# A change to a kernel

A Trainium2 kernel in raw Bass. Each change is traced through the code before it is run; then its result is given, and at the end why.

## The inputs

From the reference program:

~~~python
D_MODEL = 1024
BATCH = 1
SEQ = 1024
DEPTH = 1
GRID_W = 64
CTX_LEN = 256
H_A = 8
KV_A = 2
G_A = H_A // KV_A
DH_A = 64
WINDOW = 128
BLOCK = 128
BAND = BLOCK + 2 * WINDOW
H_B = 8
NOPE_B = 64
ROPE_B = 32
V_B = 64
Q_RANK = 384
KV_RANK = 256
MLA_SCALE = (NOPE_B + ROPE_B) ** -0.5
W_QA = H_A * DH_A
W_KA = KV_A * DH_A
W_VA = KV_A * DH_A
IN_WIDTHS = (W_QA, W_KA, W_VA, Q_RANK, KV_RANK, ROPE_B)
IN_DIM = sum(IN_WIDTHS)
SPLIT_POINTS = tuple(int(v) for v in np.cumsum(IN_WIDTHS)[:-1])
MIX_DIM = H_A * DH_A + H_B * V_B
N_EXPERTS = 16
CAP_FACTOR = 2
D_FF = 512
ROPE_BASE = 10000.0
EPS = 1e-6
CHUNK = 64
GDN_HEADS = 4
GDN_DK = 128
GDN_DV = 128
GDN_CONV = 4
ATT_HEADS = 8
ATT_DH = 64
ATT_BAND = 9
REL_CLIP = 128
D_FF_2 = 2816
FFN_CONV = 3
KEY_A = GDN_HEADS * GDN_DK
VAL_A = GDN_HEADS * GDN_DV
WIDTH_B = ATT_HEADS * ATT_DH
IN_SIZES = (KEY_A, KEY_A, VAL_A, VAL_A, GDN_HEADS, GDN_HEADS,
            WIDTH_B, WIDTH_B, WIDTH_B, D_MODEL, D_MODEL)
D_IN = sum(IN_SIZES)
def setup_inputs(seed=0):
    out = dict(first_inputs(seed))
    for name, value in second_inputs(seed + 1).items():
        if name != "x":
            out[name + "_2"] = value
    return out
def setup_inputs(seed=0):
    import zlib
    import numpy as np
    out = dict(_drawn_inputs(seed))
    spreads = {}
    factors = {'ctx': 2.696,
     'b_mod': 6.66,
     'norm_attn': 8.0,
     'norm_ffn': 6.896,
     'sink': 8.0,
     'q_norm': 8.0,
     'kv_norm': 8.0,
     'w_q_up': 2.856,
     'norm_mix_w_2': 4.714,
     'gdn_norm_w_2': 7.558,
     'norm_ffn_w_2': 13.36,
     'conv_ffn_b_2': 14.256,
     'norm_final_w_2': 7.48,
     'rel_bias_2': 3.419}
    for name, (base, spread) in spreads.items():
        noise = np.random.default_rng([zlib.crc32(name.encode()), seed]).standard_normal(out[name].shape)
        drawn = base * np.exp(spread * noise) if base else spread * noise
        out[name] = __import__('jax').numpy.asarray(drawn.astype(out[name].dtype))
    for name, factor in factors.items():
        out[name] = (out[name] * factor).astype(out[name].dtype)
    return out
~~~

## The kernel

This version passes the check below. Parts that the changes do not touch are left out, as marked.

~~~python
import numpy as np
import concourse.bass as bass
from concourse import mybir
F32 = mybir.dt.float32
BF16 = mybir.dt.bfloat16
U32 = mybir.dt.uint32
I32 = mybir.dt.int32
ALU = mybir.AluOpType
ACT = mybir.ActivationFunctionType
AX = mybir.AxisListType
P = 128
D = 1024
KD = D // P
SEQ, CTX = 1024, 256
NT, NC = SEQ // P, CTX // P
NK = NT + NC
BANK = 512
EPS = 1e-6
NEG = -1e30
# ... lines 20 to 28 left out
GH, GDK = 4, 128
CHUNK = 64
HS, DS = 8, 64
LEAD = 512
FF2 = 2816
NF2 = FF2 // P
class Chain:
    def __init__(self, eng, sem):
        self.eng, self.sem, self.n = eng, sem, 0
# ... lines 38 to 45 left out
class Core:
# ... lines 47 to 52 left out
    def sem(self, name):
        self.mine.append(self.nc.alloc_semaphore(name))
        return self.mine[-1]
    def kept_sem(self, name):
        return self.nc.alloc_semaphore(name)
# ... lines 58 to 61 left out
    def area(self, name, at, *shape, dtype=F32, parts=P):
        n = int(np.prod(shape)) * (2 if dtype == BF16 else 4) // 4
        assert at + n <= self.words, (name, at, n, self.words)
        return self.nc.alloc_sbuf_tensor_at(name, [parts, *shape], dtype, offset=self.base + 4 * at)
    def bank(self, b, n=BANK):
        return self.ps[:, BANK * b:BANK * b + n]
# ... lines 68 to 72 left out
        def _(pe):
            for i, (pieces, target, _, _) in enumerate(groups):
                if i >= 8:
                    pe.wait_ge((by_act, by_dve)[i % 2], (i - 8) // 2 + 1)
                for j, piece in enumerate(pieces):
                    m = target.shape[0]
                    last = nc.tensor.transpose(c.ps[0:m, BANK * (i % 8) + P * j:BANK * (i % 8) + P * j + P],
                                               piece, ident[:, :])
                last.then_inc(tp, 1)
        @block.scalar
        def _(act):
            for i in range(0, len(groups), 2):
                pieces, target, scale, shift = groups[i]
                act.wait_ge(tp, i + 1)
                src = c.ps[0:target.shape[0], BANK * (i % 8):BANK * (i % 8) + P * len(pieces)]
                nc.scalar.activation(target, src, ACT.Identity, scale=1.0 if scale is None else scale,
                                     bias=0.0 if shift is None else shift).then_inc(by_act, 1)
# ... lines 90 to 102 left out
def norm_tokens(c, name, x, xn, n, eps, junk, stat, before=None, arrived=None, turn=1):
# ... lines 104 to 109 left out
        def _(act):
            for t in range(n):
                if arrived is not None:
                    act.wait_ge(arrived[t], 16 * turn)
                if t:
                    act.wait_ge(sq, t)
                nc.scalar.activation(junk[:, :], x[:, t, :], ACT.Square, scale=D ** -0.5,
                                     accum_out=stat[:, 0, t:t + 1]).then_inc(sq, 1)
            act.wait_ge(sq, n)
            nc.scalar.activation(stat[:, 1, 0:n], stat[:, 0, 0:n], ACT.Sqrt, bias=eps[:, 0:1]).then_inc(sd, 1)
        @block.vector
        def _(dve):
            step = Chain(dve, link)
            dve.wait_ge(sd, 1)
            step(nc.vector.reciprocal(stat[:, 2, 0:n], stat[:, 1, 0:n]))
            for t in range(n):
                nc.vector.tensor_scalar(xn[:, t, :], x[:, t, :], stat[:, 2, t:t + 1], None, ALU.mult)
# ... lines 127 to 129 left out
    silu, spread, col, row, read, link = (c.sem(f"mod_{s}") for s in
                                          ("silu", "spread", "columns", "rows", "read", "link"))
    k.tile_in = [c.kept_sem(f"tile_in{t}") for t in range(NK)]
# ... lines 133 to 149 left out
        def _(act):
            act.wait_ge(cin, 16)
            nc.scalar.activation(k.silu_c[:, :, :], k.cond[:, :, :], ACT.Silu).then_inc(silu, 1)
# ... lines 153 to 187 left out
def project_in(c, k, d):
    nc = c.nc
    mm, vec, copied, sq, scaled, sd, rs, link, turn = (c.sem(f"in_{s}") for s in
                                                       ("product", "rotated", "copied", "squares", "scaled", "root", "recip", "banks", "link"))
    SET = 4 * BANK
    with nc.Block(no_gpsimd_drain=True) as block:
# ... lines 194 to 242 left out
        def _(act):
            n_sq = 0
            for t in range(NK):
# ... lines 246 to 257 left out
                for a, n, s in parts:
                    if n_sq:
                        act.wait_ge(sq, n_sq)
                    nc.scalar.activation(k.junk[:, 0:n], raw[:, a:a + n], ACT.Square,
                                         scale=n ** -0.5, accum_out=k.lstat[:, 0, t, s:s + 1]).then_inc(sq, 1)
                    n_sq += 1
                act.wait_ge(sq, n_sq)
                nc.scalar.activation(k.lstat[:, 1, t, 0:len(parts)], k.lstat[:, 0, t, 0:len(parts)], ACT.Sqrt,
                                     bias=k.eps[:, 0:1]).then_inc(sd, 1)
# ... lines 267 to 271 left out
def project_up(c, k, d, which):
    nc = c.nc
    mm, act_done, vec, kr, link = (c.sem(f"up{which}_{s}") for s in ("product", "copied", "rotated", "shared", "link"))
# ... lines 275 to 292 left out
        def _(act):
            for t in range(n):
                act.wait_ge(mm, t + 1)
                base = (t % 4) * 2 * BANK
                if which == "q":
                    nc.scalar.activation(k.b_tok[:, t, :, :], c.ps[:, base:base + 768].rearrange("p (h e) -> p h e", h=HB),
                                         ACT.Identity).then_inc(act_done, 1)
                else:
                    nc.scalar.activation(k.v_b[:, t, :], c.ps[:, base + 512:base + 1024], ACT.Identity).then_inc(act_done, 1)
# ... lines 302 to 328 left out
            def _(pool):
                src = k.kr_key[:, :, :].unsqueeze(2).to_broadcast([P, NK, HB, ROPE])
                for t in range(n):
                    nc.gpsimd.tensor_copy(k.b_tok[:, t, :, NOPE:QKB], src[:, t]).then_inc(kr, 1)
                pool.wait_ge(kr, n)
# ... lines 334 to 336 left out
        self.masks, self.sink, self.bias = masks, sink, bias
        self.tiles = len(values[0])
def attend_pairs(c, k, name, pairs, bufs, bias_in=None, before=None):
    nc = c.nc
    scored, apart, negmax, exped, sunk, turned, out_act, out_dve, rowed, mixed, spread, scaled, link = (
# ... lines 342 to 373 left out
    def product(v):
# ... lines 375 to 382 left out
    with nc.Block(no_gpsimd_drain=True) as block:
# ... lines 384 to 450 left out
        def _(dve):
            step = Chain(dve, link)
            for s in range(-1, n + 1):
                u = s + 1
                if u < n:
# ... lines 456 to 464 left out
                    else:
# ... lines 466 to 470 left out
                        for e in range(2):
                            step.put(nc.vector.tensor_tensor_reduce(out=pre[:, u % 2, e, 0:m], in0=scores(u, e, 0, m), in1=pair.bias[e],
                                                                    scale=1.0, scalar=NEG, op0=ALU.add, op1=ALU.max,
                                                                    accum_out=st[:, 0, e:e + 1]))
# ... lines 475 to 513 left out
def attend_latent(c, k, name, heads, bufs, before=None):
    nc = c.nc
    scored, negmax, exped, turned, out_act, out_dve, rowed, mixed, spread, scaled, link = (
# ... lines 517 to 528 left out
    def product(p):
# ... lines 530 to 543 left out
    with nc.Block(no_gpsimd_drain=True) as block:
# ... lines 545 to 629 left out
        def _(act):
            for s in range(-1, n):
# ... lines 632 to 637 left out
                if u < n:
# ... lines 639 to 642 left out
                    nc.scalar.activation(prob[:, u % 2, :], scores(u), ACT.Exp, bias=st[:, 0, u % 2:u % 2 + 1],
                                         accum_out=st[:, 1, u % 2:u % 2 + 1]).then_inc(exped, 1)
# ... lines 645 to 647 left out
def mix_out(c, k, name, aT, w, w_in_sem, gate, turn, x, out, before=None):
    nc = c.nc
    mm, read, link = (c.sem(f"{name}_{s}") for s in ("product", "read", "link"))
    with nc.Block(no_gpsimd_drain=True) as block:
# ... lines 652 to 666 left out
        def _(dve):
            for t in range(NT):
                dve.wait_ge(k.tile_in[t], 16 * turn)
                for half in range(2):
                    i = 2 * t + half
                    cols = slice(BANK * half, BANK * half + BANK)
# ... lines 673 to 690 left out
    k.w_in = c.area("w_in", F + 20480, KD, W_IN)
    k.junk = c.area("junk", F + 32000, D)
# ... lines 693 to 792 left out
def route(c, k, d):
    nc = c.nc
    logits, shifted, exped, soft, turned, idx, final, link, stored, zeroed = (
        c.sem(f"route_{s}") for s in ("logits", "shifted", "exped", "softmax", "turned", "indices", "final", "link", "xn_stored", "zeroed"))
    scratch = k.route
    aff, affT, vals, idxs, idxf, cols = scratch
    with nc.Block(no_gpsimd_drain=True) as block:
        @block.sync
        def _(sp):
            for t in range(NT):
                sp.dma_start(k.xn_dram[P * t:P * t + P, :], k.xn[:, t, :]).then_inc(stored, 16)
            sp.wait_ge(zeroed, 1)
            sp.dma_start(k.y_dram.rearrange("(t p) n -> p t n", p=P), k.zero[:, :].unsqueeze(1).to_broadcast([P, NT, D])).then_inc(stored, 16)
            sp.wait_ge(stored, 16 * (NT + 1))
# ... lines 807 to 822 left out
        def _(act):
            act.wait_ge(shifted, 1)
            nc.scalar.activation(aff[:, :, :], aff[:, :, :], ACT.Exp).then_inc(exped, 1)
# ... lines 826 to 851 left out
def experts(c, k, d):
# ... lines 853 to 857 left out
    with nc.Block(no_gpsimd_drain=True) as block:
# ... lines 859 to 957 left out
        def _(act):
            def turned(e, slot):
                act.wait_ge(s["x_turned"], e + 1)
                for q in range(4, 8):
                    last = nc.scalar.activation(xT[:, slot, q, :], c.ps[:, P * q:P * q + P], ACT.Identity,
                                                scale=k.scale_f[:, q:q + 1], bias=k.mod[:, 16 + q, 0:1])
# ... lines 964 to 967 left out
            def result(e, slot):
# ... lines 969 to 990 left out
        def _(dve):
# ... lines 992 to 1000 left out
            def result(e, slot):
# ... lines 1002 to 1016 left out
def add_experts(c, k, d):
    nc = c.nc
    link = c.sem("moe_add")
    with nc.Block(no_gpsimd_drain=True) as block:
        @block.sync
        def _(sp):
            for t in range(NT):
                sp.dma_start(k.xn[:, t, :], k.y_dram[P * t:P * t + P, :]).then_inc(k.tile_in[t], 16)
            sp.dma_start(k.norm_rows[:, :], d["norm_final"]).then_inc(k.norm_rows_in, 16)
        @block.vector
        def _(dve):
            step = Chain(dve, link)
            for t in range(NT):
                dve.wait_ge(k.tile_in[t], 16 * 3)
                step(nc.vector.tensor_tensor(k.xn[:, t, :], k.xn[:, t, :], k.gate_f[:, :], ALU.mult))
                nc.vector.tensor_tensor(k.x1[:, t, :], k.x1[:, t, :], k.xn[:, t, :], ALU.add)
def scale_rows(c, k, x, n, weights, arrived, count=16):
    nc = c.nc
    with nc.Block(no_gpsimd_drain=True) as block:
        @block.vector
        def _(dve):
            dve.wait_ge(arrived, count)
            for t in range(n):
                nc.vector.tensor_tensor(x[:, t, :], x[:, t, :], weights[:, :], ALU.mult)
def first_experts(c, k, d):
# ... lines 1042 to 1044 left out
    k.junk = c.area("junk_f", F + 24576, D)
# ... lines 1046 to 1054 left out
    k.router_in, k.norm_rows_in = c.sem("router_in"), c.kept_sem("norm_rows_in")
# ... lines 1056 to 1079 left out
def feature_rows(c, k, name, w, w_dram, n, hT, out, taps=None, acc=None, scale=None):
    nc = c.nc
    w_in = [c.sem(f"{name}_w_in{i}") for i in range(4)]
    mm, tapped, read, out_done = (c.sem(f"{name}_{s}") for s in ("product", "tapped", "read", "out"))
    K = 4
# ... lines 1085 to 1087 left out
    with nc.Block(no_gpsimd_drain=True) as block:
        @block.sync
        def _(sp):
            for slot in range(4):
                sp.dma_start(w[:, slot, :, :], w_dram[slot]).then_inc(w_in[slot], 16)
            with sp.Fori(1, n // 4) as i:
                for slot in range(4):
                    sp.wait_ge(mm, i * 4 + (slot - 3))
                    sp.dma_start(w[:, slot, :, :], w_dram[i * 4 + slot]).then_inc(w_in[slot], 16)
        @block.tensor
        def _(pe):
            with pe.Fori(0, n // 4) as i:
                for slot in range(4):
                    pe.wait_ge(w_in[slot], i * 16 + 16)
                    pe.wait_ge(read, i * 4 + (slot + 1))
                    for half in range(2):
                        for q in range(KD):
                            last = nc.tensor.matmul(both(slot)[:, BANK * half:BANK * half + BANK], w[:, slot, q, :],
                                                    hT[:, q, BANK * half:BANK * half + BANK], start=q == 0, stop=q == KD - 1)
                    last.then_inc(mm, 1)
        if taps is None:
            @block.scalar
            def _(act):
                act.sem_inc(read, 4)
                with act.Fori(0, n // 4) as i:
                    for slot in range(4):
                        act.wait_ge(mm, i * 4 + (slot + 1))
                        nc.scalar.activation(flat[:, bass.ds((i * 4 + slot) * SEQ, SEQ)], both(slot), ACT.Identity,
                                             scale=scale[:, bass.ds(i * 4 + slot, 1)]).then_inc(read, 1)
        else:
            @block.scalar
            def _(act):
                with act.Fori(0, n // 4) as i:
                    for slot in range(4):
                        f = i * 4 + slot
                        act.wait_ge(mm, f + 1)
                        nc.scalar.activation(acc[:, slot % 2, :], both(slot), ACT.Identity,
                                             scale=taps[:, bass.ds(f * K + (K - 1), 1)]).then_inc(tapped, 1)
                        act.wait_ge(out_done, f * (K - 1) + (K - 1))
                        nc.scalar.activation(flat[:, bass.ds(f * SEQ, SEQ)], acc[:, slot % 2, :], ACT.Silu)
            @block.vector
            def _(dve):
                dve.sem_inc(read, 4)
                with dve.Fori(0, n // 4) as i:
                    for slot in range(4):
                        f = i * 4 + slot
                        dve.wait_ge(tapped, f + 1)
                        for j in range(1, K):
                            if j > 1:
                                dve.wait_ge(out_done, f * (K - 1) + (j - 1))
                            nc.vector.scalar_tensor_tensor(acc[:, slot % 2, j:SEQ], both(slot)[:, 0:SEQ - j],
                                                           taps[:, bass.ds(f * K + (K - 1 - j), 1)], acc[:, slot % 2, j:SEQ],
                                                           ALU.mult, ALU.add).then_inc(out_done, 1)
                        dve.wait_ge(out_done, f * (K - 1) + (K - 1))
                        dve.sem_inc(read, 1)
def token_rows(c, k, name, hT, w, w_sem, width, finish):
    nc = c.nc
    mm, read = c.sem(f"{name}_product"), c.sem(f"{name}_read")
    with nc.Block(no_gpsimd_drain=True) as block:
        @block.tensor
        def _(pe):
            pe.wait_ge(w_sem, 16)
            for t in range(NT):
                if t >= 4:
                    pe.wait_ge(read, t - 3)
# ... lines 1153 to 1157 left out
                last.then_inc(mm, 1)
        @block.scalar
        def _(act):
            for t in range(NT):
                act.wait_ge(mm, t + 1)
                finish(act, t, c.ps[:, 2 * BANK * (t % 4):2 * BANK * (t % 4) + width]).then_inc(read, 1)
def unit_rows(c, k, qkT, n, sq, root):
    nc = c.nc
    squared, summed, rooted, link, scaled = (c.sem(f"unit_{s}") for s in ("squared", "summed", "rooted", "link", "scaled"))
    with nc.Block(no_gpsimd_drain=True) as block:
        @block.scalar
        def _(act):
            def root_of(f):
                act.wait_ge(summed, f + 1)
                if f >= 2:
                    act.wait_ge(scaled, f - 1)
                s = float(GDK) if f < GH else 1.0
                nc.scalar.activation(root[:, f % 2, :], c.ps[:, SEQ * (f % 4):SEQ * (f % 4) + SEQ], ACT.Sqrt, scale=s,
                                     bias=(k.eps_q if f < GH else k.eps)[:, 0:1]).then_inc(rooted, 1)
            for f in range(n):
                if f >= 2:
                    act.wait_ge(summed, f - 1)
                nc.scalar.activation(sq[:, f % 2, :], qkT[:, f, :], ACT.Square).then_inc(squared, 1)
# ... lines 1181 to 1184 left out
        def _(pe):
            for f in range(n):
                pe.wait_ge(squared, f + 1)
                if f >= 4:
                    pe.wait_ge(rooted, f - 3)
                for half in range(2):
                    at = SEQ * (f % 4) + BANK * half
                    last = nc.tensor.matmul(c.ps[:, at:at + BANK], k.ones[:, :], sq[:, f % 2, BANK * half:BANK * half + BANK],
                                            start=True, stop=True)
                last.then_inc(summed, 1)
        @block.vector
        def _(dve):
            step = Chain(dve, link)
            for f in range(n):
                dve.wait_ge(rooted, f + 1)
                step(nc.vector.reciprocal(root[:, f % 2, :], root[:, f % 2, :]))
                nc.vector.tensor_tensor(qkT[:, f, :], qkT[:, f, :], root[:, f % 2, :], ALU.mult).then_inc(scaled, 1)
def delta_gates(c, k, ba):
    nc = c.nc
    a1, e1, l1, g1, s1, r1, link, x1 = (c.sem(f"gates_{s}") for s in ("linear", "exp", "log", "gate", "sums", "read", "link", "decays"))
    G = k.gates
    T = NT * GH
    with nc.Block(no_gpsimd_drain=True) as block:
        @block.vector
        def _(dve):
# ... lines 1210 to 1228 left out
            nc.vector.tensor_tensor(G[:, 7, :], c.ps[:, T:2 * T], G[:, 2, :], ALU.add).then_inc(r1, 1)
# ... lines 1230 to 1234 left out
        def _(act):
# ... lines 1236 to 1241 left out
            nc.scalar.activation(G[:, 8, :], G[:, 8, :], ACT.Ln, bias=k.ones[:, 0:1]).then_inc(l1, 1)
# ... lines 1243 to 1247 left out
        def _(pe):
            pe.wait_ge(g1, 1)
            for i, lhsT in enumerate((k.tri, k.same, k.first_half, k.second_half)):
                last = nc.tensor.matmul(c.ps[:, T * i:T * i + T], lhsT[:, :], G[:, 1, :], start=True, stop=True)
            last.then_inc(s1, 1)
# ... lines 1253 to 1258 left out
        def _(dve):
            for t in range(NT):
                nc.vector.tensor_tensor(kb[:, t], ktok[:, t], v(0, t), ALU.mult)
                nc.vector.tensor_tensor(vtok[:, t], vtok[:, t], v(0, t), ALU.mult)
# ... lines 1263 to 1268 left out
        def _(dve):
            for t in range(NT):
                nc.vector.tensor_tensor(kb[:, t], ktok[:, t], v(5, t), ALU.mult).then_inc(link, 1)
                dve.wait_ge(link, t + 1)
                nc.vector.tensor_tensor(ktok[:, t], ktok[:, t], v(4, t), ALU.mult)
def delta_inverse(c, k, qT, kT, kbT, kbg, vb, PT, UV, WT, w):
    nc = c.nc
    spread, made, exps, at, masked, one, base, t1, t1_out, z, sub, fin, uv_out, wt_out = (
        c.sem(f"inv_{s}") for s in ("spread", "made", "decay", "rows", "masked", "first", "base", "t1", "t1_out", "z", "sub", "final", "uv_out", "wt_out"))
    gtri, E, LT, Lm, U, X, T = w
    LV = 6
    def bank(t, b):
        return c.bank(4 * (t % 2) + b)
# ... lines 1282 to 1286 left out
    with nc.Block(no_gpsimd_drain=True) as block:
        @block.gpsimd
        def _(pool):
            for t in range(NT):
                pool.wait_ge(at, 2 * t + 1)
                if t >= 2:
                    pool.wait_ge(fin, t - 1)
                for l in range(LV):
                    nc.gpsimd.tensor_tensor(hd(Lm[:, t % 2, l, :]), hd(LT[:, t % 2, :]),
                                            k.level[:, l, :].unsqueeze(1).to_broadcast([P, GH, P]), ALU.mult).then_inc(masked, 1)
            pool.wait_ge(masked, LV * NT)
        @block.tensor
        def _(pe):
            for pair in pairs:
                for t in pair:
# ... lines 1302 to 1311 left out
                    last.then_inc(made, 1)
                for t in pair:
# ... lines 1314 to 1317 left out
                    last.then_inc(one, 1)
# ... lines 1319 to 1349 left out
        def _(act):
            for pair in pairs:
                for t in pair:
                    act.wait_ge(made, t + 1)
                    if t >= 2:
                        act.wait_ge(at, 2 * (t - 1))
                    for h in range(GH):
                        last = nc.scalar.activation(E[:, t % 2, P * h:P * h + P], bank(t, 0)[:, P * h:P * h + P], ACT.Exp,
                                                    bias=k.gates[:, 2, GH * t + h:GH * t + h + 1])
# ... lines 1359 to 1367 left out
        def _(dve):
            for pair in pairs:
                for t in pair:
                    if t >= 2:
                        dve.wait_ge(made, t - 1)
# ... lines 1373 to 1382 left out
                for t in pair:
                    dve.wait_ge(one, t + 1)
                    nc.vector.tensor_tensor(hd(X[:, t % 2, :]), wide, hd(bank(t, 3)), ALU.subtract)
                    nc.vector.tensor_tensor(hd(U[:, t % 2, :]), wide, hd(Lm[:, t % 2, 0, :]), ALU.subtract).then_inc(base, 1)
                for l in range(1, LV):
                    for t in pair:
# ... lines 1389 to 1391 left out
                        nc.vector.tensor_tensor(U[:, t % 2, :], U[:, t % 2, :], bank(t, 1), ALU.subtract).then_inc(sub, 1)
# ... lines 1393 to 1395 left out
def delta_scan(c, k, qT, kd, PT, UV, WT, S, Sg, Us, o, tq):
    nc = c.nc
    ws, us, ku, st, sg, ot, link, qs = (c.sem(f"scan_{s}") for s in ("ws", "u", "ku", "state", "decayed", "out", "link", "qs"))
    N = SEQ // CHUNK
    with nc.Block(no_gpsimd_drain=True) as block:
# ... lines 1401 to 1424 left out
        def _(pool):
            for n in range(N):
                t, r = n // 2, n % 2
                pool.wait_ge(st, n + 1)
                if n:
                    pool.wait_ge(ku, n)
                d = k.chunk_decay[:, r, GH * t:GH * t + GH].unsqueeze(2).to_broadcast([P, GH, P])
                nc.gpsimd.tensor_tensor(Sg[:, :].rearrange("p (h n) -> p h n", h=GH), S[:, :].rearrange("p (h n) -> p h n", h=GH), d,
                                        ALU.mult).then_inc(sg, 1)
        @block.vector
        def _(dve):
            hd = lambda x: x.rearrange("p (h n) -> p h n", h=GH)
            nc.vector.memset(S[:, :], 0.0).then_inc(st, 1)
            for n in range(N):
# ... lines 1439 to 1441 left out
                nc.vector.tensor_tensor(hd(Us[rows, :]), UV[rows, t], hd(c.ps[rows, 0:BANK]), ALU.subtract).then_inc(us, 1)
# ... lines 1443 to 1447 left out
                nc.vector.tensor_tensor(S[:, :], Sg[:, :], c.bank(2), ALU.add).then_inc(st, 1)
                dve.wait_ge(link, n + 1)
                dve.wait_ge(ot, 2 * n + 1)
                nc.vector.tensor_tensor(o[rows, t], hd(tq[rows, :]), hd(c.ps[rows, 3 * BANK:4 * BANK]), ALU.add).then_inc(ot, 1)
def gated_norm(c, k, o, z, tmp, cols):
    nc = c.nc
    sums, rooted, link = (c.sem(f"gnorm_{s}") for s in ("sums", "root", "link"))
    T = NT * GH
    with nc.Block(no_gpsimd_drain=True) as block:
        @block.vector
        def _(dve):
# ... lines 1459 to 1464 left out
            dve.sem_inc(sums, 1)
            dve.wait_ge(rooted, 1)
# ... lines 1467 to 1471 left out
        def _(act):
            act.wait_ge(sums, 1)
            nc.scalar.activation(cols[:, 1, :], cols[:, 0, :], ACT.Sqrt, scale=1.0 / GDK, bias=k.eps[:, 0:1]).then_inc(rooted, 1)
def mix_branches(c, k, d, hT, aT, bT, wg, wa, wb, sig):
    nc = c.nc
    mm, sg, mul, out_s = (c.sem(f"branch_{s}") for s in ("product", "sigmoid", "scaled", "out"))
    with nc.Block(no_gpsimd_drain=True) as block:
        @block.sync
        def _(sp):
            for dst, src, s in k.branch_loads:
                sp.dma_start(dst, src).then_inc(s, 16)
        @block.tensor
        def _(pe):
            for s in k.branch_in:
                pe.wait_ge(s, 16)
            for t in range(NT):
                for half in range(2):
# ... lines 1489 to 1491 left out
                    cols = slice(BANK * half, BANK * half + BANK)
# ... lines 1493 to 1495 left out
                    last.then_inc(mm, 1)
        @block.scalar
        def _(act):
            for i in range(2 * NT):
                act.wait_ge(mm, i + 1)
                if i >= 2:
                    act.wait_ge(out_s, i - 1)
                nc.scalar.activation(sig[:, i % 2, :], c.ps[:, 4 * BANK * (i % 2):4 * BANK * (i % 2) + 2 * BANK], ACT.Sigmoid).then_inc(sg, 1)
        @block.vector
        def _(dve):
            for t in range(NT):
                for half in range(2):
                    i = 2 * t + half
                    dve.wait_ge(sg, i + 1)
                    for b in range(2):
                        at = BANK * (4 * half + 2 + b)
                        nc.vector.tensor_tensor(sig[:, half, BANK * b:BANK * b + BANK], sig[:, half, BANK * b:BANK * b + BANK],
                                                c.ps[:, at:at + BANK], ALU.mult).then_inc(mul, 1)
                dve.wait_ge(mul, 4 * (t + 1))
                for half in range(2):
                    v = lambda b: sig[:, half, BANK * b:BANK * b + BANK].rearrange("p (q n) -> p q n", q=4)
                    nc.vector.tensor_tensor(hT[:, 4 * half:4 * half + 4, P * t:P * t + P], v(0), v(1), ALU.add).then_inc(out_s, 1)
def ffn_up(c, k, d, hT, w, actT, acc):
    nc = c.nc
    w_in = [c.sem(f"ffn_w_in{i}") for i in range(2)]
    mm, tapped, conv, silu, done = (c.sem(f"ffn_{s}") for s in ("product", "tapped", "convolved", "silu", "done"))
    K = 3
    flat = actT.rearrange("p n t -> p (n t)")
    def rows(slot, g):
        return c.ps[:, 4 * BANK * slot + SEQ * g:4 * BANK * slot + SEQ * g + SEQ]
    with nc.Block(no_gpsimd_drain=True) as block:
        @block.sync
        def _(sp):
            for slot in range(2):
                sp.dma_start(w[:, slot, :, :], d["w_ffn"][slot]).then_inc(w_in[slot], 16)
            with sp.Fori(1, NF2 // 2) as i:
                for slot in range(2):
                    sp.wait_ge(mm, i * 2 + (slot - 1))
                    sp.dma_start(w[:, slot, :, :], d["w_ffn"][i * 2 + slot]).then_inc(w_in[slot], 16)
        @block.tensor
        def _(pe):
            with pe.Fori(0, NF2 // 2) as i:
                for slot in range(2):
                    f = i * 2 + slot
                    pe.wait_ge(w_in[slot], i * 16 + 16)
                    pe.wait_ge(conv, f * 4 + 4)
                    for g in range(2):
                        for half in range(2):
                            for q in range(KD):
                                last = nc.tensor.matmul(rows(slot, g)[:, BANK * half:BANK * half + BANK], w[:, slot, KD * g + q, :],
                                                        hT[:, q, BANK * half:BANK * half + BANK], start=q == 0, stop=q == KD - 1)
                    last.then_inc(mm, 1)
        @block.scalar
        def _(act):
            with act.Fori(0, NF2 // 2) as i:
                for slot in range(2):
                    f = i * 2 + slot
                    act.wait_ge(mm, f + 1)
                    act.wait_ge(done, f + 1)
                    for g in range(2):
                        nc.scalar.activation(acc[:, slot, g, :], rows(slot, g), ACT.Identity,
                                             scale=k.ffn_taps[:, bass.ds((f * 2 + g) * 4 + 2, 1)],
                                             bias=k.ffn_taps[:, bass.ds((f * 2 + g) * 4 + 3, 1)]).then_inc(tapped, 1)
                    act.wait_ge(conv, f * 4 + 10)
                    nc.scalar.activation(acc[:, slot, 0, :], acc[:, slot, 0, :], ACT.Silu).then_inc(silu, 1)
        @block.vector
        def _(dve):
            dve.sem_inc(conv, 8)
            dve.sem_inc(done, 2)
            with dve.Fori(0, NF2 // 2) as i:
                for slot in range(2):
                    f = i * 2 + slot
                    for g in range(2):
                        dve.wait_ge(tapped, f * 2 + (g + 1))
                        for j in (1, 2):
                            if j == 2:
                                dve.wait_ge(conv, f * 4 + (8 + 2 * g + 1))
                            nc.vector.scalar_tensor_tensor(acc[:, slot, g, j:SEQ], rows(slot, g)[:, 0:SEQ - j],
                                                           k.ffn_taps[:, bass.ds((f * 2 + g) * 4 + (2 - j), 1)],
                                                           acc[:, slot, g, j:SEQ], ALU.mult, ALU.add).then_inc(conv, 1)
# ... lines 1576 to 1626 stand in the diff
        @block.sync
        def _(sp):
            for dst, src in pairs:
                sp.dma_start(dst, src).then_inc(stored, 16)
            sp.wait_ge(stored, 16 * len(pairs))
def load_all(c, loads):
    with c.nc.Block(no_gpsimd_drain=True) as block:
        @block.sync
        def _(sp):
            for dst, src, s in loads:
                sp.dma_start(dst, src).then_inc(s, 16)
def second_block(c, k, d, out):
    nc = c.nc
    at = [k.F2]
    def put(name, *shape, dtype=F32):
# ... lines 1642 to 1646 left out
    def loaded(name, *shape, dtype=F32):
        t = put(name, *shape, dtype=dtype)
        loads.append((t[:], d[name]))
# ... lines 1650 to 1653 left out
    k.conv_taps, k.ffn_taps = loaded("conv_taps", 12 * 4), loaded("ffn_taps", 2 * NF2 * 4)
# ... lines 1655 to 1657 left out
    k.ba, k.cols = put("ba", NT, 2 * GH), put("cols", 2, NT * GH)
    k.second_in, k.n_second = c.sem("second_in"), len(loads)
    A = at[0]
    assert A <= k.F
    x2 = k.x1
    k.x_dram = nc.dram_tensor("x_rows", (SEQ, D), F32).ap()
    hT_dram = nc.dram_tensor("h_rows", (P, KD, SEQ), F32).ap()
    store_rows(c, "x2", [(k.x_dram[P * t:P * t + P, :], x2[:, t, :]) for t in range(NT)])
    top = c.words - NT * D
    xn = c.area("xn2", top, NT, D)
    k.junk = c.area("junk2", top - D, D)
    norm_tokens(c, "norm_2", x2, xn, NT, k.eps, k.junk, k.stat)
    with nc.Block(no_gpsimd_drain=True) as block:
        @block.sync
        def _(sp):
            for dst, src in loads:
                sp.dma_start(dst, src).then_inc(k.second_in, 16)
        @block.vector
        def _(dve):
            nc.vector.memset(k.ones[:, :], 1.0)
            nc.vector.memset(k.eps_q[:, :], EPS * GDK)
            dve.wait_ge(k.second_in, 16 * len(loads))
    hT = c.area("hT2", A, KD, SEQ)
    M = A + 8192
# ... lines 1682 to 1685 left out
    feat = c.area("featT", M, 12, SEQ)
    ring = c.area("feat_ring", M + 12288, 4, KD, P)
    acc = c.area("feat_acc", M + 16384, 2, SEQ)
    feature_rows(c, k, "delta_feat", ring, d["w_feat"], 12, hT, feat[:, :, :], k.conv_taps, acc)
    w_z = c.area("w_z", M + 12288, KD, 520)
    z = c.area("z_tok", M + 20480, NT, GH, GDK)
# ... lines 1692 to 1700 left out
    root = c.area("unit_root", M + 14336, 2, SEQ)
# ... lines 1702 to 1724 left out
    gated_norm(c, k, o, z, c.area("gnorm_tmp", W, 2, BANK), k.cols)
# ... lines 1726 to 1731 left out
    qkT = c.area("band_qkT", M, 8, SEQ)
    w_v = c.area("w_v", M + 8192, KD, 512)
    v = c.area("band_v", M + 12288, NT, 512)
    bias = c.area("band_bias", M + 16384, HS, 5 * P)
    ring = c.area("band_ring", M + 21504, 4, KD, P)
    load_all(c, [(hT[:, :, :], hT_dram, h_in[0]), (w_v[:, :, :], d["w_vb"], h_in[1]), (bias[:, :, :], d["bias"], h_in[2])])
    with nc.Block(no_gpsimd_drain=True) as block:
        @block.tensor
        def _(pe):
            pe.wait_ge(h_in[0], 16)
# ... lines 1742 to 1744 left out
    bufs = (c.area("band_prob", M + 8192, 2, 2, 5 * P), c.area("band_probT", M + 21504, 2, 10 * P), c.area("band_cols", M + 24064, 4, 5, 2),
            c.area("row_scales_2", M + 24128, 2, P), c.area("band_pre", M + 24448, 2, 2, 5 * P))
    pairs = []
    for i in range(HS // 2):
        for qt in range(NT):
# ... lines 1750 to 1756 left out
            pairs.append(Pair([qkT[64 * e:64 * e + 64, i, P * qt:P * qt + P] for e in range(2)], [(e, a, key[e][:, a:b]) for e, a, b in cuts],
                              [[v[:, t, 64 * (2 * i + e):64 * (2 * i + e) + 64] for t in range(lo, qt + 1)] for e in range(2)],
                              obT[:, i, P * qt:P * qt + P],
                              bias=[bias[:, 2 * i + e, P * (5 - n):5 * P] for e in range(2)]))
    attend_pairs(c, k, "band", pairs, bufs, bias_in=h_in[2])
    w_ga, w_gb = c.area("w_ga", M, KD, D), c.area("w_gb", M + 8192, KD, D)
    w_a, w_b = c.area("w_a", M + 16384, 4, D), c.area("w_b", M + 20480, 4, D)
    k.branch_in = [c.sem(f"branch_w_in{i}") for i in range(4)]
    k.branch_loads = [(t[:, :, :], d[n], s) for t, n, s in zip((w_ga, w_gb, w_a, w_b), ("w_ga", "w_gb", "w_a", "w_b"), k.branch_in)]
    mix_branches(c, k, d, hT, k.oaT, obT, (w_ga, w_gb), w_a, w_b, c.area("sigmoids", M + 24576, 2, D))
    mixT = c.area("mixT", M + 8192, KD, SEQ)
    groups = [([hT[:, q, P * t:P * t + P] for t in g4(t0)], mixT[:, q, P * t0:P * t0 + BANK], None, None) for t0 in (0, 4) for q in range(KD)]
    transpose_groups(c, "turn_mix", groups, k.ident)
    w_o, x = c.area("w_out_2", M, KD, D), c.area("x_2", M + 16384, NT, D)
    o_in = c.sem("w_out_2_in")
    def out_loads(sp):
        sp.dma_start(w_o[:, :, :], d["w_out_2"]).then_inc(o_in, 16)
        for t in range(NT):
            sp.dma_start(x[:, t, :], k.x_dram[P * t:P * t + P, :]).then_inc(k.tile_in[t], 16)
    mix_out(c, k, "mix_2", mixT, w_o, o_in, None, 4, x, x, before=out_loads)
    k.x3 = x
    if LAST <= 4: return
    store_rows(c, "x3", [(k.x_dram[P * t:P * t + P, :], x[:, t, :]) for t in range(NT)])
    k.junk = c.area("junk3", M, D)
    norm_tokens(c, "norm_3", x, x, NT, k.eps, k.junk, k.stat)
    groups = [([x[:, t, P * q:P * q + P] for t in g4(t0)], hT[:, q, P * t0:P * t0 + BANK], k.norm_ffn2[:, q:q + 1], None)
              for t0 in (0, 4) for q in range(KD)]
    transpose_groups(c, "turn_h4", groups, k.ident)
    actT = c.area("actT", c.words - NF2 * SEQ, NF2, SEQ)
    ring = c.area("ffn_ring", M, 2, 2 * KD, P)
    acc = c.area("ffn_acc", M + 4096, 2, 2, SEQ)
# ... lines 1788 to 1799 stand in the diff
    x["w_feat"] = slices(w[:, 0:1536], P)
    x["w_z"] = by_rows(w[:, 1536:2056])
    x["w_qkb"] = slices(w[:, 2056:3080], P)
    x["w_vb"] = by_rows(w[:, 3080:3592])
    x["w_ga"], x["w_gb"] = by_rows(w[:, 3592:4616]), by_rows(w[:, 4616:5640])
    x["conv_taps"] = np.ascontiguousarray(a["conv_qkv_w"][0].T.reshape(12, P, 4).transpose(1, 0, 2).reshape(P, 48))
    x["dt_bias"], x["a_log"], x["gdn_norm"] = rows(a["dt_bias"][0]), rows(a["a_log"][0]), rows(a["gdn_norm_w"][0])
    x["norm_mix"], x["norm_ffn2"] = columns(a["norm_mix_w"][0]), columns(a["norm_ffn_w"][0])
    x["w_a"], x["w_b"], x["w_out_2"] = by_rows(a["w_branch_a"][0]), by_rows(a["w_branch_b"][0]), by_rows(a["w_out"][0])
    up = a["w_up"][0].reshape(KD, P, 2, NF2, P)
# ... lines 1810 to 1816 stand in the diff
    bias = a["rel_bias"][0][:, np.clip(LEAD + r - j, -128, 128) + 128]
    seen = np.where(r < CHUNK, j < LEAD + CHUNK, j >= CHUNK)
    x["bias"] = np.ascontiguousarray(np.where(seen[None], bias, np.float32(NEG)).transpose(1, 0, 2))
    i, o = np.arange(P)[:, None], np.arange(P)[None, :]
    same = i // CHUNK == o // CHUNK
    x["tri"] = (same & (i <= o)).astype(np.float32)
    x["same"] = same.astype(np.float32)
    x["first_half"] = np.broadcast_to(i < CHUNK, (P, P)).astype(np.float32)
    x["second_half"] = np.broadcast_to(i >= CHUNK, (P, P)).astype(np.float32)
    x["mask_up"] = np.tile(np.where(same & (o >= i), 0.0, NEG), (1, GH)).astype("bfloat16")
    lv = [((i >> l) + 1 == (o >> l)) & ((i >> l) % 2 == 0) for l in range(6)]
    x["level"] = np.ascontiguousarray(np.stack(lv, 1).astype(np.float32))
def constants(c, k, d):
    at = [0]
    def put(name, *shape, dtype=F32, parts=P):
        n = int(np.prod(shape)) * (2 if dtype == BF16 else 4) // 4
# ... lines 1833 to 1836 left out
    k.eps, k.stat, k.tmp = put("eps", 1), put("stat", 3, NK), put("tmp", D)
    def loaded(name, *shape, dtype=F32):
        t = put(name, *shape, dtype=dtype)
        k.constants.append((t[:], d[name]))
# ... lines 1841 to 1847 left out
    k.gate_a, k.gate_f = loaded("gate_a", D), loaded("gate_f", D)
# ... lines 1849 to 1870 left out
def rope_tables(dim, heads_first=False):
# ... lines 1872 to 1875 left out
    for a, p in enumerate((pos // 64, pos % 64)):
# ... lines 1877 to 1879 left out
    return np.ascontiguousarray(table.reshape(NT, P, 2, dim).transpose(1, 0, 2, 3))
def columns(v):
    return np.ascontiguousarray(v.reshape(-1, P).T)
# ... lines 1883 to 1932 left out
~~~

## The check

Each version is built for the chip and then run in the instruction-level simulator with its race detector on. The run must end, and the outputs must be finite and agree with the reference within bounds. A version can fail by a data race, a semaphore race, a deadlock, NaN or inf, wrong values, a read of memory that it has not written, or a refusal by the build. The simulator fills memory that was never written with NaN and refuses most reads of bytes that still belong to an earlier tile.

## Change 1, to the kernel above

~~~diff
--- before.py
+++ after.py
@@ -1576,51 +1576,157 @@
                     dve.wait_ge(silu, f + 1)
                     dve.wait_ge(conv, f * 4 + 12)
                     nc.vector.tensor_tensor(flat[:, bass.ds(f * SEQ, SEQ)], acc[:, slot, 0, :], acc[:, slot, 1, :], ALU.mult).then_inc(done, 1)
-def ffn_down(c, k, d, actT, w, x):
-    nc = c.nc
-    mm, read, used = c.sem("down_product"), c.sem("down_read"), c.sem("down_used")
-    w_in = [c.sem(f"down_w_in{i}") for i in range(4)]
-    N = NF2 // 2
+def ffn_down(c, k, d, actT, w, sums, x, stat, junk, out):
+    nc = c.nc
+    RING, N, H = 8, NF2 // 2, BANK
+    w_in = [c.sem(f"down_w_in{i}") for i in range(RING)]
+    used, a_summed, b_summed, made, added, squared, meaned, rooted, inverted, scaled, stored = (
+        c.sem(f"down_{s}") for s in ("used", "a_summed", "b_summed", "product", "added", "squared", "mean", "root", "inverse", "scaled",
+                                     "stored"))
+    A11, A12, A21, A22 = (lambda j, a=a, b=b: actT[:, N * b + j, H * a:H * a + H] for a in range(2) for b in range(2))
+    B11, B12, B21, B22 = ((0, 0), (0, 1), (1, 0), (1, 1))
+    PRODUCTS = (((A11,), None, (B12, B22), ALU.subtract, ((0, 1, ALU.add), (1, 1, ALU.add))),
+                ((A11, A22), ALU.add, (B11, B22), ALU.add, ((0, 0, ALU.add), (1, 1, ALU.add))),
+                ((A11, A12), ALU.add, (B22,), None, ((0, 0, ALU.subtract), (0, 1, ALU.add))),
+                ((A12, A22), ALU.subtract, (B21, B22), ALU.add, ((0, 0, ALU.add),)),
+                ((A22,), None, (B21, B11), ALU.subtract, ((0, 0, ALU.add), (1, 0, ALU.add))),
+                ((A21, A22), ALU.add, (B11,), None, ((1, 0, ALU.add), (1, 1, ALU.subtract))),
+                ((A21, A11), ALU.subtract, (B11, B12), ALU.add, ((1, 1, ALU.add),)))
+    STEPS = 7 * N
+    arrived, a_count, b_count, n_in, n_a, n_b = [], [], [], [0] * RING, 0, 0
+    for s in range(STEPS):
+        left, _, right, _, _ = PRODUCTS[s // N]
+        n_in[s % RING] += 16 * len(right)
+        n_a, n_b = n_a + len(left) - 1, n_b + len(right) - 1
+        arrived.append(n_in[s % RING])
+        a_count.append(n_a)
+        b_count.append(n_b)
+    with_sum = [s for s in range(STEPS) if len(PRODUCTS[s // N][0]) == 2]
+    def added_upto(p, t):
+        return sum(4 * len(PRODUCTS[i][4]) for i in range(p)) + len(PRODUCTS[p][4]) * (t + 1)
+    def wait_used(eng, s):
+        if s % N == N - 1:
+            eng.wait_ge(made, 4 * (s // N + 1))
+        else:
+            eng.wait_ge(used, s + 1 - s // N)
     with nc.Block(no_gpsimd_drain=True) as block:
         @block.sync
         def _(sp):
-            for i in range(2 * N):
-                j = i - 4
-                if j >= 0 and j % N == N - 1:
-                    sp.wait_ge(mm, NT * (j // N + 1))
-                elif j >= 0:
-                    sp.wait_ge(used, j + 1 - j // N)
-                sp.dma_start(w[:, i % 4, :, :], d["w_down_2"][i // N, i % N]).then_inc(w_in[i % 4], 16)
-                if 4 <= i < 4 + NT:
-                    t = i - 4
-                    sp.dma_start(x[:, t, :], k.x_dram[P * t:P * t + P, :]).then_inc(k.tile_in[t], 16)
-            sp.dma_start(k.norm_rows2[:, :], d["norm_final_2"]).then_inc(k.norm_rows_in, 16)
+            for s in range(STEPS):
+                if s >= RING:
+                    wait_used(sp, s - RING)
+                for i, (kh, dh) in enumerate(PRODUCTS[s // N][2]):
+                    sp.dma_start(w[:, s % RING, i, :], d["w_down_2"][N * kh + s % N, dh]).then_inc(w_in[s % RING], 16)
+                if s == RING - 1:
+                    for t in range(NT):
+                        sp.dma_start(x[:, t, :], k.x_dram[P * t:P * t + P, :]).then_inc(k.tile_in[t], 16)
+                    sp.dma_start(k.norm_rows2[:, :], d["norm_final_2"]).then_inc(k.norm_rows_in, 16)
+            for t in range(NT):
+                sp.wait_ge(scaled, t + 1)
+                sp.dma_start(out[0, P * t:P * t + P, :], x[:, t, :]).then_inc(stored, 16)
+            sp.wait_ge(stored, 16 * NT)
+        @block.gpsimd
+        def _(pool):
+            for i, s in enumerate(with_sum):
+                (one, two), op, _, _, _ = PRODUCTS[s // N]
+                if i >= 4:
+                    wait_used(pool, with_sum[i - 4])
+                nc.gpsimd.tensor_tensor(sums[:, i % 4, :], one(s % N), two(s % N), op).then_inc(a_summed, 1)
         @block.tensor
         def _(pe):
-            for i in range(2 * N):
-                half, g = i // N, i % N
-                pe.wait_ge(w_in[i % 4], 16 * (i // 4 + 1))
-                for j in range(2):
-                    for t in range(NT):
-                        if half and g == 0 and j == 0:
-                            pe.wait_ge(read, t + 1)
-                        last = nc.tensor.matmul(c.bank(t), actT[:, 2 * g + j, P * t:P * t + P], w[:, i % 4, j, :],
-                                                start=g == 0 and j == 0, stop=g == N - 1 and j == 1)
-                        if g == N - 1 and j == 1 and t < NT - 1:
-                            last.then_inc(mm, 1)
-                if g == N - 1:
-                    last.then_inc(mm, 1)
+            for s in range(STEPS):
+                p, j = s // N, s % N
+                left, _, right, _, _ = PRODUCTS[p]
+                if len(right) == 2:
+                    pe.wait_ge(b_summed, b_count[s])
                 else:
+                    pe.wait_ge(w_in[s % RING], arrived[s])
+                if len(left) == 2:
+                    pe.wait_ge(a_summed, a_count[s])
+                    stationary = sums[:, (a_count[s] - 1) % 4, :]
+                else:
+                    stationary = left[0](j)
+                for t in range(4):
+                    if j == 0 and p >= 2:
+                        pe.wait_ge(added, added_upto(p - 2, t))
+                    last = nc.tensor.matmul(c.bank(4 * (p % 2) + t), stationary[:, P * t:P * t + P], w[:, s % RING, 0, :],
+                                            start=j == 0, stop=j == N - 1)
+                    if j == N - 1:
+                        last.then_inc(made, 1)
+                if j < N - 1:
                     last.then_inc(used, 1)
         @block.vector
         def _(dve):
-            for i in range(2 * NT):
-                t, half = i % NT, i // NT
-                if half == 0:
-                    dve.wait_ge(k.tile_in[t], 16 * k.turn_down)
-                dve.wait_ge(mm, i + 1)
-                cols = slice(BANK * half, BANK * half + BANK)
-                nc.vector.tensor_tensor(x[:, t, cols], x[:, t, cols], c.bank(t), ALU.add).then_inc(read, 1)
+            def b_sum(s):
+                _, _, right, op, _ = PRODUCTS[s // N]
+                if len(right) == 2:
+                    dve.wait_ge(w_in[s % RING], arrived[s])
+                    nc.vector.tensor_tensor(w[:, s % RING, 0, :], w[:, s % RING, 0, :], w[:, s % RING, 1, :], op).then_inc(b_summed, 1)
+            def add(p, t):
+                if p == 0:
+                    for a in (0, 1):
+                        dve.wait_ge(k.tile_in[4 * a + t], 16 * k.turn_down)
+                else:
+                    dve.wait_ge(added, added_upto(p - 1, t))
+                dve.wait_ge(made, 4 * p + t + 1)
+                for a, b, op in PRODUCTS[p][4]:
+                    to = x[:, 4 * a + t, H * b:H * b + H]
+                    nc.vector.tensor_tensor(to, to, c.bank(4 * (p % 2) + t), op).then_inc(added, 1)
+            def mean(t):
+                dve.wait_ge(squared, {0: 2 * t + 2, 1: 8 + 4 + t % 4 + 1}[t // 4])
+                nc.vector.tensor_tensor(stat[:, 2, t:t + 1], stat[:, 0, t:t + 1], stat[:, 1, t:t + 1], ALU.add).then_inc(meaned, 1)
+            def scale(t):
+                dve.wait_ge(rooted, t + 1)
+                nc.vector.reciprocal(stat[:, 4, t:t + 1], stat[:, 3, t:t + 1]).then_inc(inverted, 1)
+                dve.wait_ge(inverted, t + 1)
+                nc.vector.scalar_tensor_tensor(x[:, t, :], x[:, t, :], stat[:, 4, t:t + 1], k.norm_rows2[:, :], ALU.mult,
+                                               ALU.mult).then_inc(scaled, 1)
+            for s in range(3):
+                b_sum(s)
+            for s in range(STEPS):
+                p, j = s // N, s % N
+                if s + 3 < STEPS:
+                    b_sum(s + 3)
+                if p and j < 4:
+                    add(p - 1, j)
+                if p == 5 and j == 4:
+                    dve.wait_ge(k.norm_rows_in, 32)
+                if p == 5 and 4 <= j < 8:
+                    mean(j - 4)
+                    scale(j - 4)
+            for t in range(6):
+                if t < 4:
+                    add(6, t)
+                if 1 <= t < 5:
+                    mean(t + 3)
+                if t >= 2:
+                    scale(t + 2)
+        @block.scalar
+        def _(act):
+            def square(t, b):
+                nc.scalar.activation(junk[:, :], x[:, t, H * b:H * b + H], ACT.Square, scale=D ** -0.5,
+                                     accum_out=stat[:, b, t:t + 1]).then_inc(squared, 1)
+            def root(t):
+                act.wait_ge(meaned, t + 1)
+                nc.scalar.activation(stat[:, 3, t:t + 1], stat[:, 2, t:t + 1], ACT.Sqrt, bias=k.eps[:, 0:1]).then_inc(rooted, 1)
+            for t in range(4):
+                act.wait_ge(added, added_upto(4, t))
+                for b in range(2):
+                    if t or b:
+                        act.wait_ge(squared, 2 * t + b)
+                    square(t, b)
+                root(t)
+            for t in range(4, 8):
+                act.wait_ge(added, added_upto(5, t - 4))
+                act.wait_ge(squared, 8 + t - 4)
+                square(t, 0)
+            for t in range(4, 9):
+                if t < 8:
+                    act.wait_ge(added, added_upto(6, t - 4))
+                    act.wait_ge(squared, 12 + t - 4)
+                    square(t, 1)
+                if t > 4:
+                    root(t - 1)
 def store_rows(c, name, pairs):
     stored = c.sem(f"{name}_stored")
     with c.nc.Block(no_gpsimd_drain=True) as block:
@@ -1788,12 +1894,9 @@
     ffn_up(c, k, d, hT, ring, actT[:, :, :], acc)
     k.turn_down = 5
     x = c.area("x_3", A, NT, D)
-    k.norm_rows2 = c.area("norm_rows2", M + 4096, D)
-    k.junk = c.area("junk4", M + 5120, D)
-    ffn_down(c, k, d, actT, c.area("down_ring", M, 4, 2, BANK), x)
-    norm_tokens(c, "norm_4", x, x, NT, k.eps, k.junk, k.stat)
-    scale_rows(c, k, x, NT, k.norm_rows2, k.norm_rows_in, 32)
-    store_rows(c, "result", [(out[0, P * t:P * t + P, :], x[:, t, :]) for t in range(NT)])
+    k.norm_rows2 = c.area("norm_rows2", M + 10240, D)
+    ffn_down(c, k, d, actT, c.area("down_ring", M, 8, 2, BANK), c.area("down_sums", M + 8192, 4, BANK), x,
+             c.area("down_stat", M + 11264, 5, NT), c.area("junk4", M + 11328, BANK), out)
 def layout_second(x, a):
     a = {n[:-2]: v for n, v in a.items() if n.endswith("_2")}
     w = a["w_in"][0]
@@ -1810,7 +1913,7 @@
     x["w_ffn"] = np.ascontiguousarray(up.transpose(3, 1, 2, 0, 4).reshape(NF2, P, 2 * KD, P))
     taps = np.concatenate([a["conv_ffn_w"][0], a["conv_ffn_b"]], 0).reshape(4, 2, NF2, P)
     x["ffn_taps"] = np.ascontiguousarray(taps.transpose(3, 2, 1, 0).reshape(P, -1))
-    x["w_down_2"] = np.ascontiguousarray(a["w_down"][0].reshape(NF2 // 2, 2, P, 2, BANK).transpose(3, 0, 2, 1, 4))
+    x["w_down_2"] = np.ascontiguousarray(a["w_down"][0].reshape(NF2, P, 2, BANK).transpose(0, 2, 1, 3))
     x["norm_final_2"] = rows(a["norm_final_w"])
     x["qb_scale"] = np.ascontiguousarray(np.broadcast_to(np.array([DS ** -0.5] * 4 + [1.0] * 4, np.float32), (P, 8)))
     r, j = np.arange(P)[:, None], np.arange(5 * P)[None, :]
~~~

### Trace

1. The diff, in order.
   - `ffn_down` is rewritten: seven products over halves, a ring of 8 weight slots, 4 `sums` slots, semaphores `used`, `a_summed`, `b_summed`, `made`, `added`, `squared`, `meaned`, `rooted`, `inverted`, `scaled`, `stored`, and PSUM banks `4 * (p % 2) + t`. The final norm, weight scaling and output store move into the same block.
   - `second_block` places `down_ring`, `down_sums`, `norm_rows2`, `down_stat`, `junk4`, and drops `norm_tokens`, `scale_rows`, `store_rows`.
   - `w_down_2` gets layout [22, 2, P, 512].

2. Algebra. With N = 11, `A..` is `actT[:, N*b+j, H*a:H*a+H]`, where a is the token half and b the feature half. The pairs (kh, dh) index B. The destinations collect:
   - C11 = P1 - P2 + P3 + P4, which is (A11+A22)(B11+B22) - (A11+A12)B22 + (A12-A22)(B21+B22) + A22(B21-B11). The A22 terms cancel, leaving A11B11 + A12B21.
   - C12 = P0 + P2 = A11B12 - A11B22 + A11B22 + A12B22, correct.
   - C21 = P4 + P5 = A22B21 - A22B11 + A21B11 + A22B11, correct.
   - C22 = P0 + P1 - P5 + P6. A11B12 cancels -A11B12... P6 = (A21-A11)(B11+B12) supplies -A11B12, against +A11B12 from P0. The remainder is A21B12 + A22B22, correct.

3. Layout. `reshape(NF2, P, 2, BANK).transpose(0, 2, 1, 3)` indexed `[N * kh + s % N, dh]` gives features 128f..128f+127 and column half dh, shape [128, 512]. `actT` row f is written by `flat[:, bass.ds(f * SEQ, SEQ)]`, the same feature order. The two agree.

4. Space. The ring is 8·2·512 = 8192 words, ending at M+8192. `sums` is 2048 words, to M+10240. `norm_rows2` is 1024, to M+11264. `stat` is 40, to M+11304. `junk4` runs M+11328..M+11840. No two overlap. `x_3` is A..A+8192 = M. Does M+11840 stay below `actT`, at `c.words - 22528`? The previous step used up to M+8192 below it. The value of A depends on lines left out; no printed line shows an overlap.

5. Ring. Step s waits `wait_used(sp, s-8)`. For s=8 that is step 0: `used` ≥ 1. For s=18 it is step 10, the end of product 0: `made` ≥ 4. For s=19 it is step 11: `used` ≥ 11, and steps 0..9 plus 11 give 11. For the last, s=76, it is step 68: 69-6 = 63; the steps through 68 number 69, less 6 ends, 63. The tensor queue completes matmuls in program order by the Trainium skill's TensorE page, so `used` on the t=3 matmul covers the other three.

6. Arrival. Two DMAs of one slot share `w_in`. The Trainium skill's DMA page warns about shared counts: only the full total means landed. `arrived[s]` is the full total, 32 for step 0. The next DMA on that slot follows the tensor engine's use, so no later increment can fill it. For single-piece steps 22..32 and 55..65 the tensor engine waits `arrived[s]` itself.

7. In-place `b_sum(s)` reads both halves and writes half 0. The matmul waits `b_summed` ≥ `b_count[s]`. Could a reload hit half 1 while it is being read? The reload follows `used` of that step, which follows `b_summed`. Ordered.

8. Pool. `with_sum` holds 55 steps (products 1, 2, 3, 5, 6). Item i=0 is step 11, slot 0, and the tensor engine takes `(a_count[11]-1) % 4` = 0. Item i=4 waits for step 11. Item 33, step 55 (product 5), waits for item 29, step 40. Operands and output are SBUF fp32, legal for GpSimd. The block has `no_gpsimd_drain=True`; is the last sum in flight at the end? The tensor engine waits `a_summed` 55, so it is complete.

9. PSUM. Product 2, t=0 writes bank 0 after `added` ≥ `added_upto(0, 0)` = 2, both adds from bank 0. Product 6, t=3 waits `added_upto(4, 3)` = 8+8+8+4+8 = 36, every read of bank 3 included. Vector reads of product p-1 use the other four banks, after `made` ≥ 4(p-1)+t+1, attached to the bank's last matmul. `start=j == 0` and `stop=j == N-1` give one group per bank.

10. Adds into `x`. `add(0, t)` waits `tile_in[t]` and `tile_in[4+t]` at 80, one load past turn 4. Those loads are issued at s=7, before any sync wait. `add(p, t)` waits `added_upto(p-1, t)`, covering the same-engine read-after-write that the Trainium skill says needs a semaphore. The two adds in one product have different destinations.

11. Progress. At iteration s the vector engine runs `b_sum(s+3)`, needing the load of s+3, which needs the use of s-5. It then runs `add(p-1, j)`, needing product p-1, whose last sum was issued three trips earlier. Product p's first matmuls need adds of p-2, made in the previous product's trips. No cycle. For the tail, s=74..76 issue no `b_sum`.

12. Norm, first half. Tokens 0..3 are final after product 4, and ACT waits `added_upto(4, t)`. Squares: t=0,b=0 needs none; t=0,b=1 waits 1; t=3,b=1 waits 7. `mean(3)` waits 8. `root(3)` waits `meaned` 4, `scale(3)` waits `rooted` 4, then `inverted` 4. Is `scale(0)` at step 59 a cycle? It needs `root(0)`, which needs `mean(0)`, just issued. No. Its overwrite of `x[:, 0, :]` follows both squares through `squared` 2, and it follows the adds through ACT's wait.

13. Norm, second half. Column half 0 is final after product 5, and `square(4, 0)` waits `added_upto(5, 0)` and `squared` 8. Half 1 follows product 6: `square(4, 1)` waits `squared` 12. `mean(4)` waits 13, `mean(7)` waits 16. Vector t=2 runs `add(6,2)`, `mean(5)`, `scale(4)`; ACT t=5 runs `square(5,1)` then `root(4)`. `mean(5)` needs 14, given before `root(4)` blocks, and `root(4)` needs `meaned` 5, given at vector t=1. At vector t=4, `mean(7)` needs `square(7,1)`, which ACT issues before `root(6)`. It needs `added_upto(6,3)`, made at vector t=3 after `scale(5)` of that trip? The add comes first in the trip, and `scale(5)` needs `root(5)` at ACT t=6, which needs only `mean(5)`. Both halves use scale D^-0.5, so their sum is the mean square.

14. First writers. `stat` rows 0, 1 come from `accum_out`, 2 from `mean`, 3 from `root`, 4 from `reciprocal`, each before its read. `norm_rows2` is awaited at 32 before `scale(0)`. Each output DMA follows `scaled` ≥ t+1, and `stored` is awaited at 128.

15. Forecast. The riskiest new access is the reload of a ring slot summed in place; `wait_used(sp, s - RING)` after the `b_summed` wait closes it. What remains is the unseen value of A for the larger buffers, and the added rounding of the seven-product scheme in fp32, which should be small. The version is expected to pass.

Verdict before the run: it passes the check (chance of passing: 88 in 100).

### Result

The version passed the check. It also gave the right result on a Trainium2 chip.

## Why change 1 passed

A near version failed with a data race:

~~~text
RaceCondition: Single-core race (core 0)
READ(x_3_16152) without proper synchronization with prior op WRITE(x_3_16152) which is DVE instruction #1910, but this READ is only synchronized with DVE instructions through #1909.
Prior Instruction I-17025 : DVE TensorTensor wait:S[down_product]>=5 out=[dt.float32@x_3_16152_set:[[8192, 128], [1, 512]]] in=[dt.float32@x_3_16152_set:[[8192, 128], [1, 512]], dt.float32@banks_set+2048:[[4096, 128], [1, 512]]] op=AluOpType.add  update:S[down_added]++1
[cut]
~~~

From that version to this one:

~~~diff
--- before.py
+++ after.py
@@ -1667,4 +1667,6 @@
                     for a in (0, 1):
                         dve.wait_ge(k.tile_in[4 * a + t], 16 * k.turn_down)
+                else:
+                    dve.wait_ge(added, added_upto(p - 1, t))
                 dve.wait_ge(made, 4 * p + t + 1)
                 for a, b, op in PRODUCTS[p][4]:
~~~

The easiest place to break is the chain of vector-engine adds into `x`. Each `x` block is read and rewritten by several products, and `dve.wait_ge(made, 4 * p + t + 1)` orders an add only behind the matmuls and what the tensor engine had waited for. The near version lacks `dve.wait_ge(added, added_upto(p - 1, t))`.

Its prior instruction waits for `down_product` 5 = 4·1+0+1, so it is `add(1, 0)`, writing `x` block (0,0). The reader is cut; likely it is `add(2, 0)`, which subtracts into that block. `add(1, 0)` is issued at s=22, after `b_sum(21)` at s=18. Product 2 has the single operand `(B22,)`, so `b_sum` issues nothing for it, and its matmuls wait only for `w_in`, `a_summed` and `added_upto(0, t)`, none of which follows `add(1, 0)`. So `made` ≥ 9 proves nothing about `add(1, 0)`, which fits "only synchronized with DVE instructions through #1909".

Here the wait is `added_upto(1, 0)` = 8+2 = 10: eight adds of product 0 and both of `add(1, 0)`. The deciding rule is in the message and in the Trainium skill's VectorE page: queue order or the DRAIN does not make a same-engine read-after-write safe. This version passed the simulator and was right on the chip; the near version on a chip is not run.

The trace in hindsight. Step 10 decided it: it closes the read-after-write on `x` with `added_upto(p-1, t)`, the very line the near version lacks. Step 15 names the ring reload as riskiest instead.

Step 11 is false in "whose last sum was issued three trips earlier". The last sum of product p-1 is for step 11p-1 and is issued at trip 11p-4, four trips before `add(p-1, 0)` at trip 11p.

Step 13 is false in "which needs only `mean(5)`". On ACT, `root(5)` also stands behind `square(6,1)`, which needs `added_upto(6, 2)`; vector t=2 makes it, so no cycle arises.

Step 4 rested on left-out lines for A. The pass settles that space doubt, and the rounding doubt within the check's bounds.

To carry over. When a change accumulates several products into one SBUF block on the vector engine, check that each add waits for the previous add's completion count, above all where an operand needs no pre-sum and so gives no indirect ordering.
